# A change to a kernel

A Trainium2 kernel in raw Bass. Each change is traced through the code before it is run; then its result is given, and at the end why.

## The inputs

From the reference program:

~~~python
D_MODEL = 2048
BATCH = 1
SEQ = 512
DEPTH = 1
CHUNK = 64
Q_BLOCK = 128
HEAD_DIM = 128
N_FOX_HEADS = 8
N_SB_HEADS = 8
D_FOX = N_FOX_HEADS * HEAD_DIM
D_SB = N_SB_HEADS * HEAD_DIM
D_MIX = D_FOX + D_SB
D_IN = 4 * D_FOX + 3 * D_SB + N_FOX_HEADS
N_KEYS = 128
N_EXPERTS = N_KEYS * N_KEYS
PEER_HEADS = 8
PEER_TOPK = 16
PEER_DKEY = 256
PEER_HALF = PEER_DKEY // 2
PEER_TOK_BLOCK = 128
EPS = 1e-6
kernel_name = "fox_stickbreak_peer_hybrid_block"
_drawn_inputs = setup_inputs
def setup_inputs(seed: int = 0) -> dict:
    key = jax.random.key(seed)
    ks = jax.random.split(key, 14)
    f32 = jnp.float32
    nrm = lambda k, shape, scale: jax.random.normal(k, shape, f32) * scale
    return {
        "x": jax.random.normal(ks[0], (BATCH, SEQ, D_MODEL), f32),
        "attn_norm_g": 1.0 + nrm(ks[1], (DEPTH, D_MODEL), 0.02),
        "w_in": nrm(ks[2], (DEPTH, D_MODEL, D_IN), D_MODEL ** -0.5),
        "b_forget": 3.0 + nrm(ks[3], (DEPTH, N_FOX_HEADS), 0.5),
        "q_norm_g": 1.0 + nrm(ks[4], (DEPTH, HEAD_DIM), 0.02),
        "k_norm_g": 1.0 + nrm(ks[5], (DEPTH, HEAD_DIM), 0.02),
        "w_out": nrm(ks[6], (DEPTH, D_MIX, D_MODEL), D_MIX ** -0.5),
        "ffn_norm_g": 1.0 + nrm(ks[7], (DEPTH, D_MODEL), 0.02),
        "w_peer_q": nrm(ks[8], (DEPTH, D_MODEL, PEER_HEADS * PEER_DKEY), D_MODEL ** -0.5),
        "peer_sub_keys": nrm(ks[9], (DEPTH, PEER_HEADS, 2, N_KEYS, PEER_HALF), PEER_HALF ** -0.5),
        "peer_u": nrm(ks[10], (DEPTH, N_EXPERTS, D_MODEL), D_MODEL ** -0.5),
        "peer_v": nrm(ks[11], (DEPTH, N_EXPERTS, D_MODEL), PEER_HEADS ** -0.5),
    }
def setup_inputs(seed=0):
    import zlib
    import numpy as np
    out = dict(_drawn_inputs(seed))
    spreads = {}
    factors = {'q_norm_g': 7.606, 'k_norm_g': 6.608}
    for name, (base, spread) in spreads.items():
        noise = np.random.default_rng([zlib.crc32(name.encode()), seed]).standard_normal(out[name].shape)
        drawn = base * np.exp(spread * noise) if base else spread * noise
        out[name] = __import__('jax').numpy.asarray(drawn.astype(out[name].dtype))
    for name, factor in factors.items():
        out[name] = (out[name] * factor).astype(out[name].dtype)
    return out
~~~

## The kernel

This version passes the check below. Parts that the changes do not touch are left out, as marked.

~~~python
from contextlib import ExitStack
import concourse.bass as bass
from concourse import mybir
F32 = mybir.dt.float32
F32R = mybir.dt.float32r
BF16 = mybir.dt.bfloat16
U32 = mybir.dt.uint32
ALU = mybir.AluOpType
ACT = mybir.ActivationFunctionType
AX = mybir.AxisListType
P = 128
T = 512
D = 2048
TB = T // P
KC = D // P
HD = 128
NFOX = 8
NSB = 8
HEADS = NFOX + NSB
PH = 8
TOPK = 16
NKEYS = 128
GRP = 4
NGRP = NKEYS // GRP
CH = D // 512
LAG = 17
DB = TB - 1
TD = DB * P
PT = 32
PB = 16
UT = TD - PT - PB
FULL = UT // 32
PQ = P // PT
# ... lines 34 to 58 stand in the diff
LOWEST = -3.0e38
MASKED = -1.0e30
N_V = 1
N_VEND = N_V + CH * (HEADS // 4)
N_FOX = N_VEND
N_SB = N_FOX + 3 * NFOX
N_OUT = N_SB + 2 * NSB
# ... lines 66 to 68 left out
OUT_LAST = [N_OUT + OUT_ORDER.index((_c, 3)) for _c in range(CH)]
N_PQ = N_OUT + CH * (HEADS // 4)
N_PRO = N_PQ + 2 * PH
N_MAIN = N_PRO + GRP * LAG
N_TAIL = N_MAIN + 2 * GRP * NMAIN
N_END = N_TAIL + GRP * LAG
# ... lines 75 to 81 stand in the diff
ROW_BUFS = 3
TURN_AHEAD = 3
FC = 40
TAIL_SETS = [(0,)] + [(_r, _r + 1) for _r in range(1, LAG, 2)]
SET_START = [sum(CH * len(_q) for _q in TAIL_SETS[:_n]) for _n in range(len(TAIL_SETS))]
TAIL_UNITS = [(_n, _c, _r) for _n, _q in enumerate(TAIL_SETS) for _c in range(CH) for _r in _q]
# ... lines 88 to 107 left out
def build(nc, x, attn_g, w_f, w_in, b_forget, q_g, k_g, w_out, ffn_g, ffn_row, w_pq, sub_keys, u, v, u_rows,
          v_rows, out):
    ctx = ExitStack()
    with ctx:
        def sb(name, shape, dt=F32):
            return ctx.enter_context(nc.sbuf_tensor(name, shape, dt))
        def sem(name):
            return ctx.enter_context(nc.semaphore(name))
        gate_dram = nc.dram_tensor("gate_scratch", [NGRP, P, NGC, GRP * GT], F32, kind="Internal").ap()
# ... lines 117 to 130 left out
        iota128 = sb("iota128", [P, P])
        iota16 = sb("iota16", [P, TOPK])
        gains = sb("gains", [P, 2, KC])
        qk_gain = sb("qk_gain", [P, 3])
        bf = sb("bf", [PH, 1])
        eps = sb("eps", [P, 1])
        stat = sb("stat", [P, 16])
# ... lines 138 to 143 stand in the diff
        rows = [at(D * o, D) for o in (0, 1, 3, 2)]
        pair_x = acc[:, 0, :]
        pair_rows = [acc[:, 1 + b, :] for b in range(2)]
# ... lines 147 to 154 left out
        zeros = at(o_, 512)
# ... lines 156 to 182 left out
        best = at(6144, 512).rearrange("p (b h k) -> p b h k", b=TB, h=PH)
        weight = at(6144, 512).rearrange("p (r k) -> p r k", k=TOPK)
        pos_flat = at(6656, 512).bitcast(U32)
        pos = pos_flat.rearrange("p (b h k) -> p b h k", b=TB, h=PH)
        cand = at(7168, 1024).rearrange("p (b n) -> p b n", b=TB)
        pos2 = [at(7168 + 512 * c, 512).bitcast(U32) for c in range(2)]
# ... lines 189 to 195 stand in the diff
        p_h = at(4992, SLOTS)
        p_all = at(4992, SLOTS).bitcast(U32)
# ... lines 198 to 204 stand in the diff
        rows_g = [at(0, D), at(D, D), at(4096 + 2 * GRP * TD, D)]
        dots = at(9216, 2 * GM)
        h_grp = at(4096, GRP * TD)
        g_grp = at(4096 + GRP * TD, GRP * TD)
        psum = ctx.enter_context(nc.psum_tensor("bank", [P, 8 * 512], F32))
        banks = [psum[:, 512 * b:512 * b + 512] for b in range(8)]
        gemm_bank = [banks[4], banks[5]]
        main_bank = [banks[4], banks[3]]
        TURN_BANKS = [banks[b] for b in (6, 7, 0, 1, 2, 3)]
        CHUNK_BANKS = [[banks[6], banks[7], banks[4], banks[5]], banks[0:4]]
        V_BANKS = [banks[0:4], banks[4:8], banks[0:4], [banks[6], banks[7], banks[0], banks[1]]]
        GATE_BANKS = [banks[6], banks[7], banks[3], banks[1]]
# ... lines 217 to 222 stand in the diff
        act_groups = act_dram.rearrange("(g e) p t -> g p e t", e=GRP)
        x_loaded = [sem(f"x_loaded{tb}") for tb in range(TB)]
        gain_loaded = sem("gain_loaded")
        const_loaded = sem("const_loaded")
        const_base = sem("const_base")
# ... lines 228 to 279 left out
        diff_done = sem("diff_done")
        gexp_done = sem("gexp_done")
        slots_done = sem("slots_done")
# ... lines 283 to 291 stand in the diff
        h_done = sem("h_done")
        h_stored = [sem(f"h_stored{s}") for s in range(2)]
# ... lines 294 to 318 left out
        gwt_done = sem("gwt_done")
# ... lines 320 to 326 left out
        def load(sp, k, src, i=0, stride=0):
# ... lines 328 to 332 left out
            sp.dma_start(raw[s][:], src).then_inc(raw_loaded[s], 16)
# ... lines 334 to 344 left out
        def gemm(pe, k, m, i=0, stride=0, mstride=0, width=T, between=None, pair=gemm_bank):
            s, b = k % 2, m % 2
            w_h = wh[s][:].rearrange("p (c e) -> p c e", e=P)
            w_l = wl[s][:].rearrange("p (c e) -> p c e", e=P)
            pe.wait_ge(lo_done, k + 1 + stride * i)
            if not (isinstance(i, int) and m + mstride * i < 2):
                pe.wait_ge(freed[b], m // 2 + (mstride // 2) * i)
            dst = pair[b][:, 0:width]
            for c in range(KC):
                nc.tensor.matmul(dst, w_h[:, c], xh[:, c, 0:width], start=(c == 0), stop=False)
                nc.tensor.matmul(dst, w_h[:, c], xl[:, c, 0:width], start=False, stop=False)
                last = nc.tensor.matmul(dst, w_l[:, c], xh[:, c, 0:width], start=False,
                                        stop=(c == KC - 1))
                if c == KC - 1:
                    last.then_inc(unit_done, 1)
                if between is not None and c % 2 == 1:
                    between(c // 2)
        def chunk_unit(pe, k, set_, first, final, a_hi, a_lo, prev, i=0, stride=0, each=False, by_block=False):
# ... lines 363 to 419 left out
        def norm_gemm(pe, k, m, z):
            s, b = k % 2, m % 2
            if k:
                w_h = wh[s][:].rearrange("p (c e) -> p c e", e=P)
                w_l = wl[s][:].rearrange("p (c e) -> p c e", e=P)
                dst = gemm_bank[b][:]
            else:
                w_h = forget_w
                dst = gemm_bank[b][0:FC, :]
# ... lines 429 to 435 left out
            for c in range(KC):
# ... lines 437 to 440 left out
                last = nc.tensor.matmul(dst, w_h[:, c], xl[:, c, :], start=False, stop=(k == 0 and c == KC - 1))
                if k:
                    last = nc.tensor.matmul(dst, w_l[:, c], xh[:, c, :], start=False, stop=(c == KC - 1))
            last.then_inc(unit_done, 1)
        forget_w = wh[0][:, 0:KC * FC].rearrange("p (c e) -> p c e", e=FC)
        def scale_rows(dve, z, tb, cols=slice(0, D)):
            dve.wait_ge(inv_done, TB * z + tb + 1)
            nc.vector.tensor_scalar(rows[tb][:, cols], acc[:, tb, cols], stat[:, 8 + tb:9 + tb], None,
                                    ALU.mult).then_inc(row_scaled, 1)
        def scale_last(act, z):
            act.wait_ge(inv_done, TB * z + TB)
            nc.scalar.activation(rows[DB][:, D // 2:D], acc[:, DB, D // 2:D], ACT.Copy,
                                 scale=stat[:, 8 + DB:9 + DB]).then_inc(last_scaled, 1)
# ... lines 454 to 459 left out
        def tail_weights(buf, r, j=None):
            q = (r + 1) // 2
            first = 8 * (q % 2) + 4 * (r - TAIL_SETS[q][0])
# ... lines 463 to 479 left out
        def _(sp):
# ... lines 481 to 483 left out
            sp.dma_start(gains[:, 0, :], attn_g).then_inc(const_loaded, 16)
            sp.dma_start(gains[:, 1, :], ffn_g).then_inc(const_loaded, 16)
# ... lines 486 to 496 stand in the diff
            for n in range(3):
                load(sp, N_OUT + n, w_out[n])
            for tb in range(DB):
                load_x(tb)
            for n in (3, 4):
                load(sp, N_OUT + n, w_out[n])
            load(sp, N_OUT + 5, w_out[5])
            load_x(DB)
            sp.dma_start(x_tok, ffn_row.partition_broadcast(P)).then_inc(gain_loaded, 16)
# ... lines 506 to 511 stand in the diff
            sp.wait_ge(chunk_out, 8 + 16)
            sp.dma_start(acc_dram, acc[:, 0:DB, :]).then_inc(acc_stored, 16)
# ... lines 514 to 518 left out
            for q in range(PQ):
                sp.dma_start(pair_x[q * PT:(q + 1) * PT], rows[DB - 1][P - PT:P]).then_inc(pair_ready, 16)
            sp.dma_start(pair_dram, rows[DB - 1][P - PT - PB:P - PT]).then_inc(side_stored, 16)
# ... lines 522 to 526 left out
            def store_h(et, m, slot, i=0, ms=0):
                evacuated(sp, m, i, ms)
                sp.dma_start(act_dram[et], h_out[slot]).then_inc(h_stored[slot], 16)
            sp.sem_inc(gate_stored, 16)
            for s in range(2):
                sp.sem_inc(h_stored[s], 16)
            for k in range(N_PROUNITS - 1):
# ... lines 534 to 540 stand in the diff
                                     p_all[P - PT - PB:P - PT, q * NB:(q + 1) * NB]).then_inc(side_chosen, 16)
                if k == DOT_UNITS[PN - 1] + 1:
                    sp.wait_ge(pair_used, PN)
                    sp.wait_ge(side_stored, 16)
                    for q in range(QB):
                        sp.dma_start(pair_x[q * PB:(q + 1) * PB], pair_dram).then_inc(side_ready, 16)
                if k == DOT_UNITS[-1] + 3:
                    sp.wait_ge(pair_act, 2)
                    sp.wait_ge(side_one, 1)
                    for q in range(QB):
                        sp.dma_start(p_h[P - PT - PB:P - PT, q * NB:(q + 1) * NB],
                                     pb_dots[q * PB:(q + 1) * PB]).then_inc(side_back, 16)
# ... lines 553 to 562 stand in the diff
                    sp.wait_ge(h_stored[s], V_ORDER[r] * 32 + 48)
                sp.dma_start(h_grp.rearrange("p (e t) -> p e t", e=GRP)[:, :, 0:UT],
# ... lines 565 to 571 stand in the diff
            load_gates(V_ORDER[0])
            for k in (N_PROUNITS - 2, N_PROUNITS - 1):
                store_h(k, M_PRO + k, k % 2)
            def main_sp(g, v_units, v_next, last):
                for k in range(8):
                    kk = k + 2
                    if kk < 4:
                        src = u[g * 4 + (GRP * LAG + kk)]
                    elif kk < 8:
                        src = v[v_units + (kk - 4)]
                    elif not last:
                        src = u[g * 4 + (GRP * (LAG + 1) + kk - 8)]
                    else:
                        src = v[v_next + (kk - 8)]
# ... lines 586 to 615 left out
            sp.wait_ge(gather_used, 2 * SLOTS)
# ... lines 617 to 623 left out
        def _(pool):
# ... lines 625 to 630 left out
            nc.gpsimd.memset(zeros, 0.0).then_inc(const_base, 1)
            pool.wait_ge(const_base, 1)
            nc.gpsimd.iota(iota128[:], [[1, P]], base=0, channel_multiplier=0,
# ... lines 634 to 639 stand in the diff
                                    base=0, pattern=[[1, P]], channel_multiplier=-1)
            nc.gpsimd.affine_select(out=sb_mask, in_=fox_mask, compare_op=ALU.is_gt, fill=MASKED,
                                    base=0, pattern=[[1, P]], channel_multiplier=-1)
            nc.gpsimd.affine_select(out=ident[:], in_=ident[:], compare_op=ALU.not_equal, fill=1.0,
                                    base=0, pattern=[[-1, P]], channel_multiplier=1).then_inc(const_base, 1)
            pool.wait_ge(const_base, 2)
            nc.gpsimd.affine_select(out=fox_mask, in_=fox_mask, compare_op=ALU.is_ge, fill=MASKED,
                                    base=0, pattern=[[-1, P]], channel_multiplier=1)
# ... lines 648 to 651 left out
            nc.gpsimd.tensor_copy(cr, zeros[0:96 + PH]).then_inc(const_base, 1)
            pool.wait_ge(const_base, 3)
            for q in (32, 96):
                nc.gpsimd.tensor_copy(cl[q:q + PH], minus[q:q + PH]).then_inc(decay_ready, 1)
            for q in (0, 64):
                nc.gpsimd.tensor_scalar(cr[q:q + PH], minus[q:q + PH], -1.0, None,
                                        ALU.mult).then_inc(decay_ready, 1)
# ... lines 659 to 664 left out
            with pool.Fori(0, (N_PQ - 1) // 2) as i:
# ... lines 666 to 668 left out
            pool.wait_ge(last_scaled, 2)
            split_lo(pool, N_PQ + 1)
# ... lines 671 to 676 stand in the diff
                if j >= 2:
                    pool.wait_ge(pair_used, j - 1)
                if j == PN:
                    pool.wait_ge(side_chosen, 16 * QB)
                mine = p_idx[:, j:j + 1] if j < PN else pb_idx[:, j - PN:j - PN + 1]
                nc.gpsimd.indirect_dma_start(
# ... lines 683 to 689 stand in the diff
            def gather(table, slot, n):
                if n >= ROW_BUFS:
                    pool.wait_ge(gather_used, n - ROW_BUFS + 1)
                nc.gpsimd.indirect_dma_start(
                    out=rows_g[n % ROW_BUFS], out_offset=None, in_=table,
                    in_offset=bass.IndirectOffsetOnAxis(ap=g_idx[:, slot:slot + 1], axis=0)
# ... lines 696 to 702 left out
        def _(act):
            act.wait_ge(const_base, 1)
            nc.scalar.activation(warm[:], eps[:], ACT.Sqrt)
            act.wait_ge(const_ready, 1)
            def root_act(tb):
                nc.scalar.activation(stat[:, 4 + tb:5 + tb], stat[:, tb:tb + 1], ACT.Sqrt,
                                     bias=eps[:, 0:1], scale=1.0 / D).then_inc(root_done, 1)
# ... lines 710 to 729 left out
            def forget_act():
                evacuated(act, 0)
                nc.scalar.activation(ftmp, flog, ACT.Abs).then_inc(act_step, 1)
                act.wait_ge(act_step, 1)
                nc.scalar.activation(ftmp, ftmp, ACT.Exp, scale=-1.0).then_inc(act_step, 1)
                act.wait_ge(act_step, 2)
                nc.scalar.activation(ftmp, ftmp, ACT.Ln, bias=ones[0:PH, 0:1]).then_inc(act_step, 1)
            def gate_act(p):
# ... lines 738 to 740 left out
                nc.scalar.activation(gT, gemm_bank[k % 2][:], ACT.Exp, scale=-1.0).then_inc(freed[k % 2], 1)
            def exp_act(p):
                wait_from(act, pt_done, p * 4)
                for i in range(TB):
                    act.wait_ge(nmax_done, p * 4 + i + 1)
                    nc.scalar.activation(fox_at(prob, i), banks[i][:, 0:(i + 1) * P], ACT.Exp,
                                         bias=fox_stat[:, i:i + 1],
# ... lines 748 to 752 left out
            def rms_act(h):
                for c, buf in enumerate((q_sq, k_sq)):
                    act.wait_ge(ss_done, h * 2 + c + 1)
                    nc.scalar.activation(buf, banks[c][:], ACT.Sqrt, bias=eps[:, 0:1],
                                         scale=1.0 / HD).then_inc(rms_done, 1)
# ... lines 758 to 779 left out
            def softplus_act(s):
# ... lines 781 to 787 left out
                nc.scalar.activation(prob, prob, ACT.Ln, bias=ones[:, 0:1]).then_inc(ln_step, 1)
# ... lines 789 to 812 left out
            act.wait_ge(unit_done, N_OUT)
            def mix_split(k, heads=range(4)):
                first, end = 4 * k + heads[0], 4 * k + heads[-1] + 1
                act.wait_ge(mixed_done, end)
                nc.scalar.activation(xh[:, first:end, :].rearrange("p a b -> p (a b)"),
                                     mixed[:, first * T:end * T], ACT.Copy).then_inc(mix_hi, 1)
# ... lines 819 to 860 left out
            with act.Fori(1, PH) as i:
                for j in (0, 1):
                    split_hi(act, N_PQ + j + 1, i, 2)
                    query_slot(j, i, False)
            def gelu_act(k, m, slot, et, i=0, ks=0, ets=0):
# ... lines 866 to 885 stand in the diff
                split_hi(act, N_PRO + k + 1)
                if k == 3:
                    act.wait_ge(diff_done, 1)
                    nc.scalar.activation(weight, weight, ACT.Exp).then_inc(gexp_done, 1)
                if k == DOT_UNITS[-1] + 1:
# ... lines 891 to 898 stand in the diff
                            act.wait_ge(gate_stored, 16 * (b // 8 + 1))
                        act.wait_ge(gate_done, b + 3)
                        nc.scalar.activation(
                            gate_piece.rearrange("p (i t) -> p t i", t=GT)[:, 4 * (b % 8):4 * (b % 8) + 4],
                            GATE_BANKS[b % 4][:].rearrange("p (t i) -> p t i", t=4),
                            ACT.Copy).then_inc(gate_out, 1)
# ... lines 905 to 948 left out
        def _(dve):
            dve.wait_ge(const_ready, 1)
            def lo(k):
                dve.wait_ge(hi_done, k + 1)
                nc.vector.tensor_tensor(wl[k % 2][:], raw[k % 2][:], wh[k % 2][:].bitcast(F32),
                                        ALU.subtract).then_inc(lo_done, 1)
            nc.vector.tensor_copy(wh[0][:, 0:512], zeros).then_inc(forget_step, 1)
            nc.vector.tensor_copy(wh[0][:, 512:KC * FC], zeros[:, 0:KC * FC - 512]).then_inc(forget_step, 1)
# ... lines 957 to 973 left out
            def copy_out(k, dst, i=0, stride=0):
                dve.wait_ge(unit_done, k + 1 + stride * i)
                nc.vector.tensor_copy(dst, gemm_bank[k % 2][:]).then_inc(freed[k % 2], 1)
# ... lines 977 to 1139 left out
            nc.vector.tensor_tensor(rows[DB - 1][P // 2:P], rows[DB - 1][P // 2:P], x_tok[P // 2:P],
                                    ALU.mult).then_inc(pair_scaled, 1)
            dve.wait_ge(pair_scaled, 1)
            nc.vector.tensor_tensor(x_tok, rows[DB], x_tok, ALU.mult).then_inc(xtok_done, 1)
            dve.wait_ge(xtok_done, 1)
            nc.vector.memset(stat[:, 13:14], 0.0).then_inc(gate_out, len(GATE_BANKS))
            nc.vector.memset(stat[:, 14:15], 0.0).then_inc(gate_done, 2)
# ... lines 1147 to 1151 left out
            def first_pick(j):
                h, c, b = j // 2, j % 2, j % 2
                dve.wait_ge(score_done, j + 1)
                for tb in range(TB):
                    last = nc.vector.max(top_v[:, tb, h, c, 0:8], banks[b][:, tb * P:(tb + 1) * P])
# ... lines 1157 to 1160 left out
                for tb in range(TB):
                    last = nc.vector.match_replace(second[b][:, tb * P:(tb + 1) * P], top_v[:, tb, h, c, 0:8],
                                                   banks[b][:, tb * P:(tb + 1) * P], LOWEST)
                last.then_inc(score_out, 1)
                dve.wait_ge(score_out, j + 1)
                for tb in range(TB):
                    last = nc.vector.max(top_v[:, tb, h, c, 8:16], second[b][:, tb * P:(tb + 1) * P])
                picked(last)
                for tb in range(TB):
                    last = nc.vector.max_index(top_i[:, tb, h, c, 8:16], top_v[:, tb, h, c, 8:16],
                                               second[b][:, tb * P:(tb + 1) * P])
                picked(last)
            def second_pick(h):
                for tb in range(TB):
                    last = nc.vector.tensor_tensor(
# ... lines 1176 to 1179 left out
                for r in range(2):
                    e = slice(8 * r, 8 * r + 8)
                    for tb in range(TB):
                        last = nc.vector.max(best[:, tb, h, e], cand[:, tb])
                    picked(last)
                    for tb in range(TB):
                        last = nc.vector.max_index(pos[:, tb, h, e], best[:, tb, h, e], cand[:, tb])
                    picked(last)
                    if r == 0:
                        for tb in range(TB):
                            last = nc.vector.match_replace(cand[:, tb], best[:, tb, h, e], cand[:, tb], LOWEST)
# ... lines 1191 to 1199 left out
            nc.vector.tensor_tensor(weight, weight, gsum[:, 0:TB * PH].unsqueeze(2).broadcast_to(
                [P, TB * PH, TOPK]), ALU.subtract).then_inc(diff_done, 1)
            nc.vector.tensor_scalar(pos2[0], pos_flat, 4, None, ALU.logical_shift_right)
            nc.vector.tensor_scalar(pos2[1], pos_flat, 15, None, ALU.bitwise_and)
            picked(nc.vector.tensor_copy(top_flat, top_flat.bitcast(U32)))
            nc.vector.tensor_copy(pos2f[0], pos2[0])
            picked(nc.vector.tensor_copy(pos2f[1], pos2[1]))
            def lookup(t, c, half):
# ... lines 1208 to 1215 stand in the diff
                picked(nc.vector.tensor_tensor(
                    look4, look4.bitcast(F32),
                    idx_f[:, t, 4 * half:4 * half + 4, c, :].unsqueeze(2).broadcast_to([P, PH // 2, TOPK, TOPK]),
                    ALU.mult))
# ... lines 1220 to 1252 stand in the diff
                chosen = slots[DB - 1][P - PT:P]
                for q in range(PQ):
                    nc.vector.scalar_tensor_tensor(
                        out=p_idx[q * PT:(q + 1) * PT], in0=chosen[:, 0, q * PN:(q + 1) * PN], scalar=float(NKEYS),
                        in1=chosen[:, 1, q * PN:(q + 1) * PN], op0=ALU.mult, op1=ALU.add).then_inc(pair_chosen, 1)
                chosen = slots[DB - 1][P // 2:P]
                nc.vector.scalar_tensor_tensor(
                    out=p_all[P // 2:P], in0=chosen[:, 0, :], scalar=float(NKEYS), in1=chosen[:, 1, :],
                    op0=ALU.mult, op1=ALU.add).then_inc(all_chosen, 1)
            def pair_dot(j):
                dve.wait_ge(pair_gathered[j % 2], 16 * (j // 2 + 1))
                if j == PN:
                    dve.wait_ge(side_ready, 16 * QB)
                nc.vector.tensor_tensor_reduce(out=pair_rows[j % 2], in0=pair_rows[j % 2], in1=pair_x, scale=1.0,
                                               scalar=0.0, op0=ALU.mult, op1=ALU.add,
                                               accum_out=p_dots[:, j:j + 1] if j < PN else pb_dots[:, j - PN:j - PN + 1]
                                               ).then_inc(pair_used, 1)
            def pair_weights():
                dve.wait_ge(side_one, 1)
                dve.wait_ge(pair_act, 2)
                for q in range(PQ):
                    nc.vector.tensor_copy(p_h[P - PT:P, q * PN:(q + 1) * PN],
                                          p_dots[q * PT:(q + 1) * PT]).then_inc(pair_step, 1)
                dve.wait_ge(pair_step, PQ)
                dve.wait_ge(side_back, 16 * QB)
# ... lines 1278 to 1296 stand in the diff
            picked(nc.vector.reciprocal(gsum[:, TB * PH:2 * TB * PH], gsum[:, 0:TB * PH]))
# ... lines 1298 to 1323 stand in the diff
                if k == 20:
                    dve.wait_ge(side_chosen, 16 * QB)
# ... lines 1326 to 1338 stand in the diff
                                                   op1=ALU.add).then_inc(chosen_done, 1)
                if k == GATE_FROM + GATE_UNITS:
                    nc.vector.memset(stat[:, 15:16], 0.0).then_inc(choice_done, 1)
            def gate_mult(g):
# ... lines 1343 to 1347 left out
                nc.vector.tensor_tensor(gated, acts_by_chunk, gated, ALU.mult).then_inc(w_gated, 1)
            def gate_rest(g, hi, lo):
                dve.wait_ge(w_hi, g + 1)
                nc.vector.tensor_tensor(lo, gated, hi.bitcast(F32), ALU.subtract).then_inc(w_lo, 1)
# ... lines 1352 to 1358 left out
            def coefs(r):
# ... lines 1360 to 1362 left out
                nc.vector.tensor_tensor(dots[:, GM:GM + ns], dots[:, 0:ns], g_wt[:, slots_r.start:slots_r.stop],
                                        ALU.mult).then_inc(coef_done, 1)
            def add_row(r, j):
# ... lines 1366 to 1372 left out
                nc.vector.scalar_tensor_tensor(out=acc[:, DB, :], in0=rows_g[b],
                                               scalar=dots[:, GM + j:GM + j + 1], in1=acc[:, DB, :],
                                               op0=ALU.mult, op1=ALU.add).then_inc(gather_used, 1)
            dve.wait_ge(chosen_done, 1)
            dve.wait_ge(gwt_done, 1)
# ... lines 1378 to 1514 left out
        def _(pe):
# ... lines 1516 to 1628 left out
            def first_rows(e):
                if e == 2 and e not in waited:
                    waited.add(e)
# ... lines 1632 to 1654 left out
            for j in range(2):
                score_pe(j)
                gemm(pe, N_PQ + 2 + j, M_PQ + 2 + j)
            with pe.Fori(1, PH - 1) as i:
                for j in range(2):
                    score_pe(j, i)
# ... lines 1661 to 1716 stand in the diff
            with pe.Fori(0, NMAIN) as g:
                for k in range(GRP):
                    gemm(pe, N_MAIN + k, M_MAIN + k, g, 8, 4, UT, pair=main_bank)
# ... lines 1720 to 1785 left out
~~~

## The check

Each version is built for the chip and then run in the instruction-level simulator with its race detector on. The run must end, and the outputs must be finite and agree with the reference within bounds. A version can fail by a data race, a semaphore race, a deadlock, NaN or inf, wrong values, a read of memory that it has not written, or a refusal by the build. The simulator fills memory that was never written with NaN and refuses most reads of bytes that still belong to an earlier tile. The race detector takes semaphore waits and drains, with what follows from them, as order. Queue order serves between TensorE's matmuls and transposes, except in the row-tile case below; on another engine it does not order a compute instruction's write after an earlier compute instruction's read, whatever the distance. It also counts as data races, when nothing orders them, two engines on one PSUM bank and 32-partition quadrant, reads included; two matmuls from different row tiles of one tiling mode into one bank and quadrant; and two Pool instructions in which different Q7 cores both read or both write the same 16 partitions, the cores being counted from each operand's start partition. A wait on an engine's compute instruction covers its earlier compute instructions. Most reads of SBUF or PSUM bytes last written under another tensor's name are refused, padding included.

## Change 1, to the kernel above

~~~diff
--- before.py
+++ after.py
@@ -34,25 +34,25 @@
 NMAIN = NGRP - LAG
 GT = 32
 NGC = TD // GT
-GATE_FROM = 16
+SB = DB - 1
+GATE_FROM = 40
 GATE_STEP = 2
-GATE_UNITS = DB * 32 // GATE_STEP
+GATE_UNITS = 32 // GATE_STEP
 GATE_PARTS = (2, 5)
-LOOK_ORDER = (2, 0, 1, 3)
-LOOK_AT = {1: GATE_FROM, 3: GATE_FROM + 38}
-TURN_AT = (13, GATE_FROM + 12, GATE_FROM + 28)
-PAIR_TURN = GATE_FROM + 40
+LOOK_ORDER = (0, 2, 1, 3)
+LOOK_AT = {2: 8, 1: 12, 3: GATE_FROM + GATE_UNITS + 1}
+TURN_AT = GATE_FROM - 2
+PAIR_TURN = GATE_FROM + 8
 GM = 6
 SLOTS = PH * TOPK
 PN = SLOTS // PQ
-ACT_ROWS = [_b for _b in range(0, (TD - PT - PB) // 4, 2 * GATE_STEP)]
-assert GATE_STEP == 2
 QB = P // PB
 NB = SLOTS // QB
-DOT_UNITS = sorted([8, 9, 11, 12, 13, 14, 15] + list(range(20, 39)) + list(range(21, 38, 3)) +
-                   list(range(40, 52)) + list(range(42, 52, 3)))
-assert len(DOT_UNITS) == PN + NB and DOT_UNITS[PN - 1] == 38 and DOT_UNITS[PN] == 40
-assert GATE_FROM == 16 and UT % 16 == 0 and FULL == UT // GT and PAIR_TURN < GATE_FROM + (SLOTS - PB - PT) // 4 + 32
+DOT_UNITS = sorted(list(range(13, 33)) + list(range(16, 32, 2)) + list(range(17, 24, 2)) +
+                   list(range(35, 45)) + list(range(36, 46, 2))[:5] + [43])
+assert len(DOT_UNITS) == PN + NB and DOT_UNITS[PN - 1] == 32 and DOT_UNITS[PN] == 35 and DOT_UNITS[-1] == 44
+assert UT % 16 == 0 and PAIR_TURN < GATE_FROM + (P - PB - PT) // (4 * GATE_STEP)
+FILL = SB * P // GT * GRP * GT
 EPS = 1e-6
 SQ_ACT = (0, 2, 3)
 SCALE = float(HD) ** -0.5
@@ -75,7 +75,7 @@
 N_PROUNITS = GRP * LAG
 LO_DVE = N_PRO + 4
 assert N_PQ % 2 == 1 and (LO_DVE - N_PQ) % 2 == 0
-assert GATE_STEP * GATE_UNITS == DB * 32 and GATE_FROM + GATE_UNITS < N_PROUNITS - 2
+assert GATE_STEP * GATE_UNITS == 32 and GATE_FROM + GATE_UNITS < N_PROUNITS - 2
 M_PQ = N_OUT - M_SHIFT
 M_PRO = M_PQ + 2 * PH
 M_MAIN = M_PRO + GRP * LAG
@@ -138,6 +138,9 @@
         warm = sb("warm", [P, 1])
         g_idx = sb("g_idx", [P, SLOTS], U32)
         g_wt = sb("g_wt", [P, SLOTS])
+        token_of = sb("token_of", [P, SB])
+        place_of = sb("place_of", [P, SB])
+        quarter = sb("quarter", [P, 2], U32)
         arena = sb("arena", [P, 12432])
         def at(o, n, parts=P):
             return arena[0:parts, o:o + n]
@@ -189,7 +192,12 @@
         pos2f = [at(7168 + 512 * c, 512) for c in range(2)]
         slots = [at(4096 + 256 * q, 256).rearrange("p (a b) -> p a b", a=2) for q in range(3)]
         slots = [slots[0], slots[1], slots[2], slots[0]]
-        slotT = [at(o, 384).rearrange("p (a b) -> p a b", a=3) for o in (6656, 8192)]
+        slotT = at(6656, 384).rearrange("p (a b) -> p a b", a=3)
+        places = [at(8192 + P * t, P) for t in range(SB)]
+        where = [p.bitcast(U32) for p in places]
+        expert_u = at(0, P).bitcast(U32)
+        expert_m = at(P, P).bitcast(U32)
+        partial = at(2 * P, P)
         gsum = at(4864, 2 * TB * PH)
         p_idx = at(4928, PN).bitcast(U32)
         p_dots = at(4960, PN)
@@ -198,7 +206,6 @@
         pb_idx = at(12432 - 2 * NB, NB).bitcast(U32)
         pb_dots = at(12432 - NB, NB)
         look = gl[:, 0:1024]
-        minus_g = at(7040, P)
         gate_piece = at(0, NKEYS * GT)
         h_out = [at(9616 + D, UT), at(9616 + D + UT, UT)]
         hot_gate = [at(8592, 512), at(8592 + 512, 512)]
@@ -217,6 +224,7 @@
         DENSE_BANKS = [banks[5:8], banks[0:3]]
         dense_sum = [psum[:, 512 * b:512 * (b + DB)].rearrange("p (t n) -> p t n", t=DB) for b in (5, 0)]
         gate_groups = gate_dram.rearrange("g p c n -> g p (c n)")
+        gate_cells = gate_dram.rearrange("g p c (n o) -> (g p c n) o", o=1)
         gate_chunks = gate_dram.rearrange("g p c n -> c p g n")
         acts_by_chunk = h_grp.rearrange("p (e c t) -> p e c t", e=GRP, t=GT)
         gated = g_grp.rearrange("p (c e t) -> p e c t", e=GRP, t=GT)
@@ -283,9 +291,10 @@
         slots_turned = sem("slots_turned")
         slotT_done = sem("slotT_done")
         hot_done = sem("hot_done")
-        minus_done = sem("minus_done")
-        diff_step = sem("diff_step")
-        row_done = sem("row_done")
+        gates_zeroed = sem("gates_zeroed")
+        place_step = sem("place_step")
+        placed = sem("placed")
+        scattered = [sem(f"scattered{t}") for t in range(SB)]
         gate_done = sem("gate_done")
         gate_out = sem("gate_out")
         gate_stored = sem("gate_stored")
@@ -486,11 +495,16 @@
             sp.dma_start(qk_gain[:, 0:1], q_g).then_inc(const_loaded, 16)
             sp.dma_start(qk_gain[:, 1:2], k_g).then_inc(const_loaded, 16)
             sp.dma_start(bf[:], b_forget).then_inc(const_loaded, 16)
+            def zero_gates(g):
+                sp.dma_start(gate_groups[g][:, 0:FILL].rearrange("p (a n) -> p a n", n=512),
+                             zeros.unsqueeze(1).broadcast_to([P, FILL // 512, 512])).then_inc(gates_zeroed, 16)
+            sp.wait_ge(const_base, 1)
             for n in (1, 2):
                 load(sp, n, w_in[n - 1])
             with sp.Fori(0, (N_OUT - 3) // 2) as i:
                 for k in (3, 4):
                     load(sp, k, w_in[i * 2 + k - 1], i, 2)
+                zero_gates(i)
             def load_x(tb):
                 sp.wait_ge(mix_lo, tb + 2)
                 sp.dma_start(acc[:, tb, :], x[tb * P:(tb + 1) * P, :]).then_inc(x_loaded[tb], 16)
@@ -506,6 +520,7 @@
             with sp.Fori(0, 5) as i:
                 for k in (6, 7):
                     load(sp, N_OUT + k, w_out[i * 2 + k], i, 2)
+                zero_gates(i + (N_OUT - 3) // 2)
             load(sp, N_PQ, w_pq[0])
             load(sp, N_PQ + 1, w_pq[1])
             load(sp, N_PQ + 2, w_pq[2])
@@ -534,7 +549,7 @@
                 load(sp, N_PRO + k + 2, u[k + 2])
                 if k:
                     store_h(k - 1, M_PRO + k - 1, (k - 1) % 2)
-                if k == 9:
+                if k == 13:
                     sp.wait_ge(all_chosen, 1)
                     for q in range(QB):
                         sp.dma_start(pb_idx[q * PB:(q + 1) * PB],
@@ -553,10 +568,10 @@
                 if k == DOT_UNITS[-1] + 5:
                     sp.wait_ge(pair_used, PN + NB)
                     sp.dma_start(acc[:, 0:DB, :], acc_dram).then_inc(acc_back, 16)
-                for q in range(NGC):
+                for q in range(P // GT):
                     if k == GATE_FROM + 1 + (8 * q + 7) // GATE_STEP:
                         sp.wait_ge(gate_out, 8 * q + 8 + len(GATE_BANKS))
-                        sp.dma_start(gate_chunks[q], gate_piece.rearrange("p (g n) -> p g n", g=NGRP)
+                        sp.dma_start(gate_chunks[SB * P // GT + q], gate_piece.rearrange("p (g n) -> p g n", g=NGRP)
                                      ).then_inc(gate_stored, 16)
             def load_acts(r):
                 for s in range(2):
@@ -565,7 +580,9 @@
                              act_groups[V_ORDER[r]]).then_inc(grp_loaded, 16)
             def load_gates(group):
                 sp.dma_start(g_grp, gate_groups[group]).then_inc(grp_loaded, 16)
-            sp.wait_ge(gate_stored, 16 * NGC + 16)
+            sp.wait_ge(gate_stored, 16 * (P // GT) + 16)
+            for t in range(SB):
+                sp.wait_ge(scattered[t], 16 * SLOTS)
             sp.wait_ge(choice_done, 1)
             load(sp, N_MAIN + 1, u[N_PROUNITS + 1])
             load_acts(0)
@@ -634,6 +651,9 @@
                            allow_small_or_imprecise_dtypes=True)
             nc.gpsimd.iota(iota16[:], [[1, TOPK]], base=0, channel_multiplier=0,
                            allow_small_or_imprecise_dtypes=True)
+            nc.gpsimd.iota(token_of[:], [[P // GT * GRP * GT, SB]], base=0, channel_multiplier=1,
+                           allow_small_or_imprecise_dtypes=True)
+            nc.gpsimd.iota(quarter[:, 0:1], [[0, 1]], base=0, channel_multiplier=1)
             nc.gpsimd.affine_select(out=neg_tri, in_=neg_ones, compare_op=ALU.is_ge, fill=0.0,
                                     base=0, pattern=[[-1, P]], channel_multiplier=1)
             nc.gpsimd.affine_select(out=strict, in_=ones[:], compare_op=ALU.is_gt, fill=0.0,
@@ -671,6 +691,24 @@
             with pool.Fori(0, (LO_DVE - N_PQ - 2) // 2) as i:
                 split_lo(pool, N_PQ + 2, i, 2)
                 split_lo(pool, N_PQ + 3, i, 2)
+            def scatter_gate(t, j):
+                if j == 0:
+                    pool.wait_ge(placed, t + 1)
+                elif j % TOPK == 0:
+                    pool.wait_ge(scattered[t], 16 * j)
+                nc.gpsimd.indirect_dma_start(
+                    out=gate_cells, out_offset=bass.IndirectOffsetOnAxis(ap=where[t][:, j:j + 1], axis=0),
+                    in_=best[:, t].rearrange("p h k -> p (h k)")[:, j:j + 1], in_offset=None,
+                    compute_op=ALU.add).then_inc(scattered[t], 16)
+            first_heads = 4
+            pending = [(0, first_heads)]
+            for h in range(PH):
+                pending += [(1, h)] + [(0, first_heads + 1 + h)] * (first_heads + 1 + h < PH)
+            pending = [(t, h * TOPK + j) for t, h in pending for j in range(TOPK)]
+            pool.wait_ge(gates_zeroed, 16 * NGRP)
+            pool.wait_ge(gwt_done, 1)
+            for j in range(first_heads * TOPK):
+                scatter_gate(0, j)
             pool.wait_ge(acc_stored, 16)
             pool.wait_ge(pair_chosen, PQ)
             for j in range(PN + NB):
@@ -683,7 +721,10 @@
                     out=pair_rows[j % 2], out_offset=None, in_=u_rows,
                     in_offset=bass.IndirectOffsetOnAxis(ap=mine, axis=0)
                 ).then_inc(pair_gathered[j % 2], 16)
-            pool.wait_ge(gate_stored, 16 * NGC + 16)
+                for t, slot in pending[4 * j:4 * j + 4]:
+                    scatter_gate(t, slot)
+            assert len(pending) == 4 * (PN + NB)
+            pool.wait_ge(gate_stored, 16 * (P // GT) + 16)
             pool.wait_ge(choice_done, 1)
             nc.gpsimd.memset(h_grp.rearrange("p (e t) -> p e t", e=GRP)[:, :, UT:TD], 1.0).then_inc(ones_set, 1)
             pool.wait_ge(chosen_done, 1)
@@ -866,20 +907,6 @@
                 act.wait_ge(unit_done, k + 1 + ks * i)
                 act.wait_ge(h_stored[slot], 16 + 8 * (et - slot) + 8 * ets * i)
                 nc.scalar.activation(h_out[slot], gemm_bank[m % 2][:, 0:UT], ACT.Gelu).then_inc(freed[m % 2], 1)
-            def rows_act(b):
-                mine = slotT[b // 32 % 2]
-                act.wait_ge(minus_done, b // 32 + 1)
-                act.wait_ge(gate_done, b + 1)
-                for n in range(4 * (b % 32), 4 * (b % 32) + 4):
-                    dst = hot_gate[b % 2][:, n % 4 * P:n % 4 * P + P]
-                    nc.scalar.activation(dst, iota128[:], ACT.Abs, bias=mine[:, 0, n:n + 1],
-                                         scale=-1.0).then_inc(diff_step, 1)
-                for n in range(4 * (b % 32), 4 * (b % 32) + 4):
-                    dst = hot_gate[b % 2][:, n % 4 * P:n % 4 * P + P]
-                    act.wait_ge(diff_step, 4 * ACT_ROWS.index(b) + n % 4 + 1)
-                    last = nc.scalar.activation(dst, dst, ACT.Relu, bias=mine[:, 2, n:n + 1],
-                                                scale=minus_g[:, n:n + 1])
-                last.then_inc(row_done, 1)
             for k in range(N_PROUNITS):
                 if k:
                     gelu_act(N_PRO + k - 1, M_PRO + k - 1, (k - 1) % 2, k - 1)
@@ -891,8 +918,6 @@
                     act.wait_ge(pair_used, PN + NB)
                     nc.scalar.activation(p_dots, p_dots, ACT.Gelu).then_inc(pair_act, 1)
                     nc.scalar.activation(pb_dots, pb_dots, ACT.Gelu).then_inc(pair_act, 1)
-                if GATE_STEP * (k + 1 - GATE_FROM) in ACT_ROWS:
-                    rows_act(GATE_STEP * (k + 1 - GATE_FROM))
                 if GATE_FROM < k <= GATE_FROM + GATE_UNITS:
                     for b in range(GATE_STEP * (k - 1 - GATE_FROM), GATE_STEP * (k - GATE_FROM)):
                         if b % 8 == 0:
@@ -1208,8 +1233,6 @@
                 s0 = t * P + 64 * half
                 look3 = look.rearrange("p (s j) -> p s j", j=TOPK)
                 look4 = look.rearrange("p (h k j) -> p h k j", h=PH // 2, k=TOPK)
-                if t == DB:
-                    dve.wait_ge(slots_turned, 1)
                 picked(nc.vector.tensor_tensor(
                     look3, pos2f[c][:, s0:s0 + 64].unsqueeze(2).broadcast_to([P, 64, TOPK]),
                     iota16[:].unsqueeze(1).broadcast_to([P, 64, TOPK]), ALU.is_equal))
@@ -1220,33 +1243,34 @@
                 nc.vector.tensor_reduce(slots[t][:, c, 64 * half:64 * half + 64], look3.bitcast(F32), AX.X,
                                         ALU.add).then_inc(slots_done, 1)
                 dve.wait_ge(slots_done, 4 * LOOK_ORDER.index(t) + 2 * c + half + 1)
-            def take_slots(t):
-                dve.wait_ge(slots_turned, t + 1)
-                nc.vector.tensor_copy(slotT[t % 2].rearrange("p a b -> p (a b)"), banks[0][:, 0:3 * P]
+            def place(t):
+                first = 4 * t
+                nc.vector.tensor_copy(expert_u, slots[t][:, 0, :]).then_inc(place_step, 1)
+                nc.vector.tensor_scalar(partial, slots[t][:, 1, :], float(NGC * GRP * GT), place_of[:, t:t + 1],
+                                        ALU.mult, ALU.add).then_inc(place_step, 1)
+                dve.wait_ge(place_step, first + 2 + 2)
+                nc.vector.tensor_scalar(expert_m, expert_u, GRP - 1, None, ALU.bitwise_and).then_inc(place_step, 1)
+                nc.vector.scalar_tensor_tensor(out=partial, in0=slots[t][:, 0, :], scalar=float(P * NGC * GT),
+                                               in1=partial, op0=ALU.mult, op1=ALU.add).then_inc(place_step, 1)
+                dve.wait_ge(place_step, first + 2 + 4)
+                nc.vector.scalar_tensor_tensor(out=where[t], in0=expert_m, scalar=float(GT - P * NGC * GT),
+                                               in1=partial, op0=ALU.mult, op1=ALU.add).then_inc(placed, 1)
+            def take_slots():
+                dve.wait_ge(slots_turned, 1)
+                nc.vector.tensor_copy(slotT.rearrange("p a b -> p (a b)"), banks[0][:, 0:3 * P]
                                       ).then_inc(slotT_done, 1)
-                dve.wait_ge(slotT_done, t + 1)
+                dve.wait_ge(slotT_done, 1)
             def hot(b):
-                turned_slots = slotT[b // 32 % 2]
-                n0 = 4 * (b % 32)
+                n0 = 4 * b
                 dve.wait_ge(gate_done, b + 1)
                 last = nc.vector.tensor_tensor(
                     gh[:, (b % 2) * 512:(b % 2) * 512 + 512].rearrange("p (t n) -> p t n", t=4),
                     iota128[:].unsqueeze(1).broadcast_to([P, 4, NKEYS]),
-                    turned_slots[:, 1, n0:n0 + 4].unsqueeze(2).broadcast_to([P, 4, NKEYS]), ALU.is_equal)
-                if n0 == 0:
-                    t = b // 32
-                    if t:
-                        dve.wait_ge(row_done, len([a for a in ACT_ROWS if a < b]))
-                    nc.vector.tensor_scalar(minus_g, turned_slots[:, 2, :], -1.0, None,
-                                            ALU.mult).then_inc(minus_done, 1)
-                if b in ACT_ROWS:
-                    dve.wait_ge(minus_done, b // 32 + 1)
-                for n in range(n0, n0 + 4) if b not in ACT_ROWS else ():
+                    slotT[:, 1, n0:n0 + 4].unsqueeze(2).broadcast_to([P, 4, NKEYS]), ALU.is_equal)
+                for n in range(n0, n0 + 4):
                     last = nc.vector.tensor_scalar(hot_gate[b % 2][:, (n - n0) * P:(n - n0 + 1) * P], iota128[:],
-                                                   turned_slots[:, 0, n:n + 1], turned_slots[:, 2, n:n + 1],
+                                                   slotT[:, 0, n:n + 1], slotT[:, 2, n:n + 1],
                                                    ALU.is_equal, ALU.mult)
-                    if b % 4 == 0 and n == n0:
-                        last.then_inc(row_done, 1)
                 last.then_inc(hot_done, 1)
             dve.wait_ge(lo_done, LO_DVE)
             def pair_index():
@@ -1278,19 +1302,21 @@
                 mine = best[P // 2:P, DB - 1].rearrange("p h k -> p (h k)")
                 nc.vector.tensor_tensor(mine, mine, p_h[P // 2:P], ALU.mult).then_inc(pair_done, 1)
             def take_pair():
-                dve.wait_ge(slots_turned, DB + 1)
-                nc.vector.tensor_copy(slotT[(DB - 1) % 2][:, 2, P - PT - PB:P], banks[0][:, 3 * P - PT - PB:3 * P]
+                dve.wait_ge(slots_turned, 2)
+                nc.vector.tensor_copy(slotT[:, 2, P - PT - PB:P], banks[0][:, 3 * P - PT - PB:3 * P]
                                       ).then_inc(slotT_done, 1)
-                dve.wait_ge(slotT_done, DB + 1)
-            lo(N_PRO + 4)
-            lookup(2, 0, 0)
-            lo(N_PRO + 5)
-            lookup(2, 0, 1)
-            lo(N_PRO + 6)
-            lookup(2, 1, 0)
-            lo(N_PRO + 7)
-            lookup(2, 1, 1)
-            pair_index()
+                dve.wait_ge(slotT_done, 2)
+            nc.vector.tensor_scalar(quarter[:, 1:2], quarter[:, 0:1], 5, None,
+                                    ALU.logical_shift_right).then_inc(place_step, 1)
+            dve.wait_ge(place_step, 1)
+            for t in range(SB):
+                last = nc.vector.scalar_tensor_tensor(
+                    out=place_of[:, t:t + 1], in0=quarter[:, 1:2], scalar=float(GRP * GT - GT),
+                    in1=token_of[:, t:t + 1], op0=ALU.mult, op1=ALU.add)
+            last.then_inc(place_step, 1)
+            for n in range(4):
+                lo(N_PRO + 4 + n)
+                lookup(0, n // 2, n % 2)
             lo(N_PRO + 8)
             dve.wait_ge(gexp_done, 1)
             picked(nc.vector.tensor_reduce(gsum[:, 0:TB * PH], weight, AX.X, ALU.add))
@@ -1298,26 +1324,20 @@
             picked(nc.vector.tensor_tensor(weight, weight, gsum[:, TB * PH:2 * TB * PH].unsqueeze(2).broadcast_to(
                 [P, TB * PH, TOPK]), ALU.mult))
             nc.vector.tensor_copy(g_wt[:].rearrange("p (h k) -> p h k", h=PH), best[:, DB]).then_inc(gwt_done, 1)
+            place(0)
             dve.wait_ge(pair_ready, 16 * PQ)
-            for k in range(8, GATE_FROM):
-                lo(N_PRO + k + 1)
-                if k < 12:
-                    lookup(0, (k - 8) // 2, (k - 8) % 2)
-                if k == TURN_AT[0]:
-                    take_slots(0)
-                for j, at_unit in enumerate(DOT_UNITS):
-                    if at_unit == k:
-                        pair_dot(j)
-            hot(0)
-            hot(1)
-            for k in range(GATE_FROM, N_PROUNITS):
+            for k in range(8, N_PROUNITS):
                 ahead = GATE_STEP * (k - GATE_FROM) + 2
                 lo(N_PRO + k + 1)
-                if ahead < DB * 32:
+                if 0 <= ahead < 32:
                     hot(ahead)
-                for t in (1, DB):
+                for t in (2, 1, DB):
                     if LOOK_AT[t] <= k < LOOK_AT[t] + 4:
                         lookup(t, (k - LOOK_AT[t]) // 2, (k - LOOK_AT[t]) % 2)
+                if k == LOOK_AT[2] + 3:
+                    pair_index()
+                if k == LOOK_AT[1] + 3:
+                    place(1)
                 for j, at_unit in enumerate(DOT_UNITS):
                     if at_unit == k:
                         pair_dot(j)
@@ -1326,13 +1346,12 @@
                     nc.vector.memset(p_h[P // 2:P - PT], 1.0).then_inc(side_one, 1)
                 if k == DOT_UNITS[-1] + 3:
                     pair_weights()
-                if ahead + 1 < DB * 32:
-                    hot(ahead + 1)
-                for t in range(1, DB):
-                    if k == TURN_AT[t]:
-                        take_slots(t)
+                if k == TURN_AT:
+                    take_slots()
                 if k == PAIR_TURN:
                     take_pair()
+                if 0 <= ahead + 1 < 32:
+                    hot(ahead + 1)
                 if k == LOOK_AT[DB] + 4:
                     nc.vector.scalar_tensor_tensor(out=g_idx[:], in0=slots[DB][:, 0, :], scalar=float(NKEYS),
                                                    in1=slots[DB][:, 1, :], op0=ALU.mult,
@@ -1661,56 +1680,47 @@
                     gemm(pe, N_PQ + 2 + j, M_PQ + 2 + j, i, 2, 2)
             score_pe(0, PH - 1)
             score_pe(1, PH - 1)
-            def turn_slots(t):
-                pe.wait_ge(slots_done, 4 * LOOK_ORDER.index(t) + 4)
-                if t:
-                    pe.wait_ge(slotT_done, t)
-                else:
-                    pe.wait_ge(gwt_done, 1)
-                for a, src in enumerate((slots[t][:, 0, :], slots[t][:, 1, :],
-                                         best[:, t].rearrange("p h k -> p (h k)"))):
+            def turn_slots():
+                pe.wait_ge(slots_done, 4 * LOOK_ORDER.index(SB) + 4)
+                pe.wait_ge(gwt_done, 1)
+                for a, src in enumerate((slots[SB][:, 0, :], slots[SB][:, 1, :],
+                                         best[:, SB].rearrange("p h k -> p (h k)"))):
                     mm = nc.tensor.transpose(banks[0][:, a * P:(a + 1) * P], src, ident[:])
                 mm.then_inc(slots_turned, 1)
             def turn_pair():
                 pe.wait_ge(pair_done, 1)
-                pe.wait_ge(slotT_done, DB)
-                nc.tensor.transpose(banks[0][:, 2 * P:3 * P], best[:, DB - 1].rearrange("p h k -> p (h k)"),
+                pe.wait_ge(slotT_done, 1)
+                nc.tensor.transpose(banks[0][:, 2 * P:3 * P], best[:, SB].rearrange("p h k -> p (h k)"),
                                     ident[:]).then_inc(slots_turned, 1)
             def gate_batch(b, i):
                 pe.wait_ge(hot_done, i * (4 * GATE_STEP) + b + 1)
-                if b % 4 == 0:
-                    pe.wait_ge(row_done, i * GATE_STEP + b // 4 + 1)
                 pe.wait_ge(gate_out, i * (4 * GATE_STEP) + b + 1)
                 for n in range(4):
                     mm = nc.tensor.matmul(GATE_BANKS[b % 4][:, n * P:(n + 1) * P],
                                           gh[:, (b % 2) * 512 + n * P:(b % 2) * 512 + (n + 1) * P].bitcast(F32),
                                           hot_gate[b % 2][:, n * P:(n + 1) * P], start=True, stop=True)
                 mm.then_inc(gate_done, 1)
-            for k in range(GATE_FROM):
-                if k == TURN_AT[0]:
-                    turn_slots(0)
-                gemm(pe, N_PRO + k, M_PRO + k, width=UT)
+            def plain_units(first, end):
+                with pe.Fori(0, (end - first) // 2) as i:
+                    for r in range(2):
+                        gemm(pe, N_PRO + first + r, M_PRO + first + r, i, 2, 2, UT)
             def gate_units(i):
                 for r in range(4):
                     def between(part):
                         if part in GATE_PARTS:
                             gate_batch(GATE_STEP * r + GATE_PARTS.index(part), i)
                     gemm(pe, N_PRO + GATE_FROM + r, M_PRO + GATE_FROM + r, i, 4, 4, UT, between)
-            turn_iters = [(TURN_AT[t] - GATE_FROM) // 4 for t in (1, 2)]
-            with pe.Fori(0, turn_iters[0]) as i:
-                gate_units(i)
-            turn_slots(1)
-            with pe.Fori(turn_iters[0], turn_iters[1]) as i:
-                gate_units(i)
-            turn_slots(2)
-            with pe.Fori(turn_iters[1], (PAIR_TURN - GATE_FROM) // 4) as i:
+            plain_units(0, TURN_AT)
+            turn_slots()
+            plain_units(TURN_AT, GATE_FROM)
+            with pe.Fori(0, (PAIR_TURN - GATE_FROM) // 4) as i:
                 gate_units(i)
             turn_pair()
             with pe.Fori((PAIR_TURN - GATE_FROM) // 4, GATE_UNITS // 4) as i:
                 gate_units(i)
             for k in range(GATE_FROM + GATE_UNITS, N_PROUNITS):
                 gemm(pe, N_PRO + k, M_PRO + k, width=UT)
-            pe.wait_ge(gate_out, DB * 32 + len(GATE_BANKS))
+            pe.wait_ge(gate_out, 32 + len(GATE_BANKS))
             def v_chunk(k, d, c, a_hi, a_lo, i, stride, dstride):
                 chunk_unit(pe, k, DENSE_BANKS[c % 2], True, True, a_hi, a_lo,
                            lambda tb: pe.wait_ge(chunk_out, 19 + 3 * d + tb + 3 * dstride * i), i, stride)
~~~

### Trace

1. Hunks in order.
- Constants: `SB = 2`, `GATE_FROM = 40`, `GATE_UNITS = 16`, `LOOK_ORDER = (0, 2, 1, 3)`, `LOOK_AT = {2: 8, 1: 12, 3: 57}`, `TURN_AT = 38`, `PAIR_TURN = 48`, new `DOT_UNITS`, `FILL`.
- Assert on `GATE_UNITS`.
- New SBUF tensors `token_of`, `place_of`, `quarter`.
- Arena views: one `slotT`, `places`/`where` at 8192, `expert_u`, `expert_m`, `partial` at 0..384; `minus_g` removed.
- `gate_cells`, a one-element-per-row view of `gate_dram`.
- Semaphores: `gates_zeroed`, `place_step`, `placed`, `scattered[0..1]` replace `minus_done`, `diff_step`, `row_done`.
- SP: `zero_gates` in two loops, `pb_idx` load moved to k=13, four gate stores, waits on `scattered`.
- Pool: two iotas, `scatter_gate` (indirect accumulate DMA), changed `gate_stored` wait.
- ACT: `rows_act` removed.
- DVE: `lookup` loses a wait; `place`, `take_slots`, `hot`, `take_pair` and the unit loop are rewritten.
- PE: `turn_slots`, `turn_pair`, `gate_batch`, `plain_units`, final `gate_out` wait.

2. Constants. N_VEND = 1+16 = 17, N_SB = 41, N_OUT = 57. NGC = 12, SLOTS = 128, PN = 32, NB = 16, UT = 336, NGRP = 32. `DOT_UNITS`: 20+8+4 = 32 entries ending at 32, then 10+5+1 = 16 from 35 to 44. PAIR_TURN 48 < 40+80//8 = 50. GATE_FROM+GATE_UNITS = 56 < 66. The asserts hold. `pending` has 1+8+3 = 12 heads, 192 entries = 4·48.

3. Zero fill. FILL = 2·128//32·4·32 = 1024. The first loop runs (57−3)//2 = 27 trips, groups 0..26, and the second covers 27..31. That is 32 DMAs, and `pool.wait_ge(gates_zeroed, 16 * NGRP)` asks for the full 512. The source `zeros` is written by the Pool memset that gives `const_base` its first increment, and SP waits for it. Is `zeros` overwritten while the second loop still reads it? Its offset `o_` and the lines that reuse the arena are left out, so this stays undecided.

4. Index arithmetic. A cell is g·196608 + p·1536 + c·128 + e·32 + tok. With key0 = s0, `partial` = s1·1536 + place + s0·49152, and `where` adds (s0&3)·(32−49152). The total is (s0>>2)·196608 + (s0&3)·32 + s1·1536 + place. place = t·512 + p + (p>>5)·96 = (4t + p>>5)·128 + p%32. For t=1, p=127 it is 512+127+288 = 927 < 1024, inside the zeroed part. The largest intermediate is about 6.44M < 2^24, exact in fp32. Within one DMA the 128 partitions have distinct `place`, so indices are unique, as the Trainium skill, DMA: Bandwidth & Descriptors, requires.

5. `place_step` counts. The preamble gives 1, then 2. `place(0)` adds two and waits 4, adds two and waits 6; `place(1)` waits 8 and 10. Each wait equals the whole count issued so far. The read of `place_of` in `place(0)` follows the `picked` waits of the lookups, which cover earlier DVE work. `place(1)` rewrites `expert_u` and `partial`, which the last instruction of `place(0)` read; `lookup` waits on `slots_done` between them, so that write is ordered.

6. New iotas. They come before the `affine_select` carrying the second `const_base` increment, and DVE starts with `wait_ge(const_ready, 1)`. The increment of `const_ready` is left out. The iotas only write, each core its own partitions.

7. Scatter waits. `scatter_gate(0, 0)` follows `gates_zeroed`, `gwt_done` (weights normalised) and `placed ≥ 1`. At j=16, 32, 48, `wait_ge(scattered[0], 16*j)` equals every DMA issued on that semaphore, so it is a full count. The `pending` order keeps this: (0,4) waits 1024 after 64 DMAs, (1,0) waits `placed ≥ 2`, (0,5) waits 1280 after 80. No partial count occurs.

8. Scatters with no wait between them. For j=1..15 neither branch of `scatter_gate` fires. Sixteen accumulating DMAs are therefore in flight, each with `out=gate_cells`, the whole scratch tensor. Do they share bytes? For one token and head the sixteen slots are distinct candidate positions, so the pairs (s0, s1) differ, and different tokens differ in `place`. The touched cells are disjoint within a head. The same expert across heads is separated by the wait at `j % TOPK == 0`. t=0 and t=1 run together unordered, on c = 0..3 and 4..7, again disjoint. The Trainium skill, DMA: Bandwidth & Descriptors, forbids an accumulate beside another access of the same bytes, and by touched cell none occurs. If the detector takes the declared pattern rather than the resolved cells, j=0 and j=1 already conflict; the Trainium skill does not say which. The question remains open.

9. Stores to `gate_chunks[8..11]` cover c = 8..11, outside the scattered cells. `load_gates` follows `gate_stored ≥ 80` (16 seed + 4 stores) and `scattered[t] ≥ 2048`, both full counts.

10. Arena overlap at 0..384 with `gate_piece`. ACT writes it for b=0 after `gate_done ≥ 3`, which follows `hot(0)` at k=39, after `place(1)` at k=15 on DVE. Did anything else hold 0..384? `rows[0]` = at(0, D). Its readers lie in left-out lines ahead of or within the query phase, and the top-k results depend on that phase. `where` at 8192..8448 overlaps `cand` nowhere (7168..8192) and ends below `hot_gate` at 8592. It is reused by `g_grp` (5632..7168)? No: g_grp ends at 7168. `rows_g[2]` = 7168..9216 does overlap, and its gathers follow `choice_done` on Pool, but Pool prints no wait on `scattered`. Pool waits `gate_stored` 80, `choice_done`, `chosen_done`, then `gather` n=2 writes `rows_g[2]`. The last scatters, (1,7) slots 112..127, read `where[1]` at 8320..8448 and are issued up to j=47.

11. Following step 10: is there a chain from those last scatters to gather n=2? `gather` waits on `gather_used` only for n ≥ 3. The waits on `scattered[1]` at Pool stop at 16·112. `gate_stored`, `choice_done` and `chosen_done` come from SP stores and DVE, which do not wait on `scattered` before them. DMAs on one queue are not ordered. The callers of `gather` (696 to 702) are left out and might add a wait. In the passing code 8192..8576 was `slotT[1]`, read only by engines covered by `gate_stored`. On the printed lines, the write of `rows_g[2]` is unordered against the index reads, if those count as lasting until DMA completion. The `h_grp` memset at 4096..5632 misses `best` (6144..6656), which SP overwrites only after `scattered`.

12. Removed wait in `lookup(DB)`: `slots[3]` aliases `slots[0]`, now read only by `place(0)` on DVE, with later DVE waits between.

13. Deadlock. Pool reaches (1,0) at j=4 and needs `placed ≥ 2` from k=15. DVE dots before it: units 13, 14 (j=0,1); unit 15 (j=2) comes after `place(1)`. Gathers 0..4 are issued by then. `pair_chosen` comes at k=11, and `all_chosen` precedes SP k=13. `hot(0)`, `hot(1)` run at k=39 after `take_slots` at k=38. PE's `turn_slots` follows unit 37. `turn_pair` precedes unit 48; `take_pair` at k=48 precedes `hot(19)`. Batch 20 is first to need the replaced tokens 80..127, at k=49. PE needs `pair_done` from k=47. No cycle appears.

14. Weighing. Counts, indices and progress close. Two unordered spots remain on the new scatters: the index reads of `where[1]` against the `rows_g[2]` gather, with no printed wait, and sixteen accumulates in flight on one declared tensor. Both lead to a data race, so that is the forecast, with a pass possible if the left-out lines order the gather and cells are tracked singly.

Verdict before the run: it fails with a data race (chance of passing: 42 in 100).

### Result

The version failed with a data race.

~~~text
RaceCondition: Single-core race (core 0)
WRITE(arena) without proper synchronization with prior op READ(arena) that updates scattered1 to 2000, but this WRITE only waited on scattered1 >= 1984. The current op is SDMA packets on SWDGE queue 0 (qPoolDynamic) engines 0,1,2,3,4,5,6,7,8,9,10,11,12,13,14,15 (#306 on engine 0).
Prior Instruction I-1957 :  PL DMACopy out=[dt.float32@gate_scratch_set:[[1, 6291456], [1, 1]]] in=[dt.float32@arena_set+6396:[[12432, 128], [1, 1]], dt.uint32@arena_set+8444:[[12432, 128], [1, 1]], R[Pool_last_index_1955]] queue=qPoolDynamic mode=Copy oob_is_err=True cce_op=AluOpType.add single_packet=False ant_dge_precooked=False  update:S[scattered1]+=16
Current Instruction I-1979 :  PL DMACopy out=[dt.float32@arena_set+7168:[[12432, 128], [1, 2048]]] in=[dt.float32@in_u_rows_set:[[2048, 16384], [1, 2048]], dt.uint32@g_idx_set+2:[[128, 128], [1, 1]], R[Pool_last_index_1977]] queue=qPoolDynamic mode=Copy oob_is_err=True cce_op=AluOpType.bypass single_packet=False ant_dge_precooked=False  update:S[gathered2]+=16
~~~

## Trying a fix

Steps 10 and 11 found this. Instruction I-1957 is slot 124 of `where[1]` (8192 + 128 + 124 = 8444), which raises `scattered1` to 16·125 = 2000. Instruction I-1979 is gather n=2 into `rows_g[2]` at 7168, ordered only after 1984. Pool needs the full count first.

~~~diff
--- before.py
+++ after.py
@@ -726,4 +726,6 @@
             assert len(pending) == 4 * (PN + NB)
             pool.wait_ge(gate_stored, 16 * (P // GT) + 16)
+            for t in range(SB):
+                pool.wait_ge(scattered[t], 16 * SLOTS)
             pool.wait_ge(choice_done, 1)
             nc.gpsimd.memset(h_grp.rearrange("p (e t) -> p e t", e=GRP)[:, :, UT:TD], 1.0).then_inc(ones_set, 1)
~~~

Each `scattered[t]` ends at 16·128 = 2048, so both waits are full counts and every index read of `where` precedes the gathers. All scatters are already issued on Pool and need nothing later, so no deadlock arises. The early `choice_done` at k=56 looks harmless: SP's later `load_acts` follows units beyond k=61, and the Pool memset misses `slots[0]`. Wrong values or a race in the left-out main phase remain possible. Chance of passing: 84 in 100.

The patched version passed the check.

The pass confirms that the two full `scattered` waits remove the reported order gap and that no further fault shows in the check; the patched version was not run on a chip. The patch cures the fault. It holds the Pool `memset` and gathers 0 and 1, which do not write `where`, behind the last scatters, so that overlap is given up. The waits could instead stand just before `gather` n=2. The wait on `scattered[0]` was not tested alone.

## Why change 1 failed

The rule is in the Trainium skill, DMA: Bandwidth & Descriptors: a shared queue does not by itself order two DMAs, and the order that can be relied on is a wait on the completion semaphore for the full increment. Within one ring, a later packet's write does come after an earlier packet's read, but nothing is ordered across the engines over which the packets of a DMA are spread. Before the change those arena bytes held `slotT[1]`, read by DVE and ACT upstream of `gate_stored`, for which Pool already waited. Whether a chip would be harmed is unsettled, since it was not run.

The trace in hindsight. Steps 10 and 11 decided it: `where[1]` inside `rows_g[2]`, with no Pool wait for the full count of `scattered[1]` before `gather` n=2. Taken literally, step 10's "Pool prints no wait on `scattered`" is false: `scatter_gate` waits on it, but only for counts up to 16·112, as step 11 says.

Step 5 is false in "`expert_u` and `partial`, which the last instruction of `place(0)` read": it reads `expert_m` and `partial`; `expert_u` is read by the `bitwise_and`.

Step 13's "Gathers 0..4 are issued by then" is one too many if "then" is `place(1)`: gather j=4 waits for `pair_used` 3, and the third dot comes after `place(1)`, so only gathers 0..3 can be issued before it. The finding of no cycle stands, since `place(1)` does not wait for gather 4.

Step 11's 16·112 = 1792 is the last printed wait on `scattered[1]` at Pool. Step 11's "DMAs on one queue are not ordered" is too broad, because within one ring a later packet's write follows an earlier packet's read. As for the 1984 in the message: the row gather j=47 is issued after scatter slots up to 123 of `where[1]`, DVE waits for its full count in `pair_dot`, and Pool then waits for `choice_done` from DVE. This puts 124 scatters' reads, 16·124 = 1984, before `gather` n=2. Slots 124 to 127 are issued after that row gather and stay open.

The result settles step 11's doubt: the left-out callers of `gather` add no covering wait. Step 8's second suspect, sixteen accumulates on `gate_cells`, remains in the patched version, so the checker accepts it, and step 14's "Both lead to a data race" is false for it. Steps 3, 6 and 10 (`zeros`, `const_ready`, `rows[0]`) rested on left-out lines.

To carry over. When a change gives a DMA an index or source buffer in a shared arena, list every later view over those bytes and check that each overwrite is ordered after the DMA's full completion count, by a wait of the issuing engine or through another engine's wait, or after something else that itself follows the DMA's reads. Check the last DMAs of a series separately: order that covers the earlier ones need not reach them.
